# A change to a kernel

A Trainium2 kernel in Tile. Each change is traced through the code before it is run; then its result is given, and at the end why.

## The inputs

From the reference program:

~~~python
D_MODEL = 1024
BATCH = 1
SEQ = 512
DEPTH = 2
GRID_W = 64
CTX_LEN = 256
EPS = 1e-6
ROPE_BASE = 10000.0
ATTN_BLOCK = 128
A_HEADS = 4
A_DK = 128
A_DV = 128
A_WIDTH = A_HEADS * A_DK
HGRN_CHUNK = 16
B_HEADS = 4
B_HALF = 64
B_DV = 2 * B_HALF
B_WIDTH = B_HEADS * B_DV
EVEN_IN = 5 * A_WIDTH + 3 * B_WIDTH
C_HEADS = 16
C_KV_HEADS = 4
C_HEAD_DIM = 64
C_WINDOW = 128
ODD_IN = (C_HEADS + 2 * C_KV_HEADS) * C_HEAD_DIM
N_EXPERTS = 16
N_GROUPS = 4
EXPERTS_PER_GROUP = N_EXPERTS // N_GROUPS
TOP_K = 2
D_EXPERT = 1024
MOE_BLOCK = 128
N_EVEN = (DEPTH + 1) // 2
N_ODD = DEPTH // 2
kernel_name = 'hybrid_hgrn2_diffattn_swa_groupmoe_dit'
F32 = jnp.float32
_drawn_inputs = setup_inputs
def setup_inputs(seed: int = 0) -> dict:
    key = jax.random.key(seed)
    ks = jax.random.split(key, 24)
    d = D_MODEL
    nrm = jax.random.normal
    return {
        'x': nrm(ks[0], (BATCH, SEQ, d), F32),
        'c': nrm(ks[1], (BATCH, d), F32),
        'ctx': nrm(ks[2], (BATCH, CTX_LEN, d), F32),
        'c_ctx': nrm(ks[3], (d,), F32),
        'ada_w': nrm(ks[4], (DEPTH, d, 6 * d), F32) * (0.5 * d ** -0.5),
        'ada_b': nrm(ks[5], (DEPTH, 6 * d), F32) * 0.02,
        'norm_mix_g': 1.0 + 0.02 * nrm(ks[6], (DEPTH, d), F32),
        'norm_ffn_g': 1.0 + 0.02 * nrm(ks[7], (DEPTH, d), F32),
        'even_w_in': nrm(ks[8], (N_EVEN, d, EVEN_IN), F32) * d ** -0.5,
        'even_w_out': nrm(ks[9], (N_EVEN, A_WIDTH + B_WIDTH, d), F32) * (A_WIDTH + B_WIDTH) ** -0.5,
        'hgrn_lb_logits': 0.1 * nrm(ks[10], (DEPTH + 1, 2, A_WIDTH), F32),
        'hgrn_onorm_g': 1.0 + 0.02 * nrm(ks[11], (N_EVEN, A_DV), F32),
        'diff_lambda': 0.1 * nrm(ks[12], (N_EVEN, 4, B_HALF), F32),
        'diff_subln_g': 1.0 + 0.02 * nrm(ks[13], (N_EVEN, B_DV), F32),
        'odd_w_qkv': nrm(ks[14], (N_ODD, d, ODD_IN), F32) * d ** -0.5,
        'odd_w_out': nrm(ks[15], (N_ODD, C_HEADS * C_HEAD_DIM, d), F32) * (C_HEADS * C_HEAD_DIM) ** -0.5,
        'swa_sink': 0.5 * nrm(ks[16], (N_ODD, C_HEADS), F32),
        'router_w': nrm(ks[17], (d, N_EXPERTS), F32) * d ** -0.5,
        'router_b': 0.01 * nrm(ks[18], (N_EXPERTS,), F32),
        'moe_w_gate': nrm(ks[19], (DEPTH, N_EXPERTS, d, D_EXPERT), F32) * d ** -0.5,
        'moe_w_up': nrm(ks[20], (DEPTH, N_EXPERTS, d, D_EXPERT), F32) * d ** -0.5,
        'moe_w_down': nrm(ks[21], (DEPTH, N_EXPERTS, D_EXPERT, d), F32) * D_EXPERT ** -0.5,
        'final_norm_g': 1.0 + 0.02 * nrm(ks[22], (d,), F32),
    }
def setup_inputs(seed=0):
    import zlib
    import numpy as np
    out = dict(_drawn_inputs(seed))
    spreads = {}
    factors = {'norm_mix_g': 2.731,
     'hgrn_lb_logits': 8.0,
     'hgrn_onorm_g': 3.161,
     'diff_subln_g': 3.577,
     'swa_sink': 64.0,
     'final_norm_g': 8.117}
    for name, (base, spread) in spreads.items():
        noise = np.random.default_rng([zlib.crc32(name.encode()), seed]).standard_normal(out[name].shape)
        drawn = base * np.exp(spread * noise) if base else spread * noise
        out[name] = __import__('jax').numpy.asarray(drawn.astype(out[name].dtype))
    for name, factor in factors.items():
        out[name] = (out[name] * factor).astype(out[name].dtype)
    return out
~~~

## The kernel

This version passes the check below. Parts that the changes do not touch are left out, as marked.

~~~python
from contextlib import ExitStack
import numpy as np
import concourse.bass as bass
import concourse.tile as tile
from concourse import mybir
from concourse.bass import ds
FT = mybir.dt.float32
FR = mybir.dt.float32r
BF = mybir.dt.bfloat16
I32 = mybir.dt.int32
U8 = mybir.dt.uint8
AF = mybir.ActivationFunctionType
OP = mybir.AluOpType
AX = mybir.AxisListType
PSUM = bass.MemoryType.PSUM
DRAM = bass.MemoryType.DRAM
D = 1024
SEQ = 512
CTX = 256
NT = 6
NL = 4
EPS = 1e-6
NE = 16
OVMAX = 12
# ... lines 25 to 38 left out
def const_arrays():
# ... lines 40 to 85 left out
    masks = np.concatenate(m, 1).astype(np.float32)
    return np.concatenate(cols, 1).astype(np.float32), masks, off
def body(tc, a):
    nc = tc.nc
    V, S, G, T = nc.vector, nc.scalar, nc.gpsimd, nc.tensor
    off = const_arrays()[2]
    def row_bc(ap, n, offset=0):
        return bass.AP(tensor=ap.tensor, offset=ap.offset + offset, ap=[[0, 128], [1, n]])
    with ExitStack() as top:
        cp = top.enter_context(tc.tile_pool(name="const", bufs=1))
        dp = top.enter_context(tc.tile_pool(name="dram", bufs=1, space=DRAM))
        rawp = top.enter_context(tc.tile_pool(name="raw", bufs=4))
        wp = top.enter_context(tc.tile_pool(name="wp", bufs=5))
        ct = cp.tile([128, a["const"].shape[1]], FT, name="ct")
        S.dma_start(ct[:, :128], a["const"][:, :128])
        def C(k):
            return ct[:, off[k][0]:off[k][0] + off[k][1]]
        ident = C("ident")
        onesb = cp.tile([128, 128], BF, name="onesb")
        V.memset(onesb, 1.0)
        mhalf = cp.tile([128, 8], FT, name="mhalf")
        V.memset(mhalf, -0.5)
# ... lines 108 to 114 stand in the diff
            V.tensor_scalar(v, ss, 1.0 / width, EPS, OP.mult, OP.add)
            r = pool.tile([128, n], FT, name="rr")
            G.tensor_tensor(r, v, mhalf[:, :n], OP.pow)
            return r
        def load_raw(ap, pool=None):
            shape = list(ap.shape)
            n = int(np.prod(shape[1:]))
            raw = (pool or rawp).tile([128, 2048], FT, name="raw")
            v = raw[:, :n]
            if len(shape) == 3:
                v = v.rearrange("p (a b) -> p a b", a=shape[1])
                nc.sync.dma_start(v, ap)
            else:
                v = v.rearrange("p (a b c) -> p a b c", a=shape[1], b=shape[2])
                for i in range(shape[2]):
                    nc.sync.dma_start(v[:, :, i], ap[:, :, i])
            return v
        def split(raw):
            k, n = raw.shape[1], int(np.prod(raw.shape[2:]))
            step = min(k, 1024 // n)
            out = []
            for k0 in range(0, k, step):
                src = raw[:, k0:k0 + step]
                parts = []
                for x in ("wh", "wl"):
                    t = wp.tile([128, 1024], FR, name=x)[:, :step * n]
                    parts.append(t)
                if len(raw.shape) == 4:
                    v = [x.rearrange("p (k a b) -> p k a b", k=step, a=raw.shape[2]) for x in parts]
                else:
                    v = [x.rearrange("p (k a) -> p k a", k=step) for x in parts]
                S.activation(v[0], src, AF.Copy)
                V.tensor_sub(v[1], src, v[0].bitcast(FT))
                f = [x.rearrange("p (k a) -> p k a", k=step) for x in parts]
                out += [(f[0][:, i], f[1][:, i]) for i in range(step)]
            return out
        def finish(gen):
            while True:
                try:
                    next(gen)
                except StopIteration as e:
                    return e.value
        def mm3(o, xh, xl, wh, wl, start, stop):
            T.matmul(o, xh, wh, start=start, stop=False)
            T.matmul(o, xh, wl, start=False, stop=False)
            T.matmul(o, xl, wh, start=False, stop=stop)
        def conditioning():
            with tc.tile_pool(name="cnd", bufs=1) as p, tc.tile_pool(name="cndp", bufs=1, space=PSUM) as pp:
# ... lines 163 to 165 left out
                ps = pp.tile([128, 16], FT, name="ps")
# ... lines 167 to 171 left out
        def ada_group(pool, acc, li, grp, burst=2):
            w = a["ada_w"][li, :, 2048 * grp:2048 * grp + 2048].rearrange("(k p) n -> p k n", p=128)
            p0 = 0 if grp else 64
            gr = pool.tile([128, 512], FT, name="gr", bufs=1)
            br = gr[64 - p0:68 - p0]
            V.memset(gr[p0:p0 + 64], 0.0)
            G.dma_start(br, a["ada_b"][li, 2048 * grp:2048 * grp + 2048].rearrange("(i n) -> i n", i=4))
            if grp != 1:
                g = a["norm_ffn_g" if grp else "norm_mix_g"]
# ... lines 181 to 187 stand in the diff
                    ps = acc()
                if k == 0:
                    for i in range(4):
                        T.matmul(ps[32 * i:32 * i + 32], ident[64 - p0:68 - p0, 64 - p0 + i:65 - p0 + i].to_broadcast([4, 32]), br, start=True, stop=False,
                                 tile_position=(64 - p0, 32 * i))
                raw = raws.pop(0)
# ... lines 194 to 201 stand in the diff
                    elif grp == 1 or burst < 8:
                        S.activation(row, ps, AF.Copy)
                    if k < 7:
                        yield
            src = row if burst < 8 else ps
            if grp != 1:
                if src is ps:
                    S.activation(row[64 - p0:128 - p0], src[64 - p0:128 - p0], AF.Copy)
                V.scalar_tensor_tensor(row[p0:p0 + 64], src[p0:p0 + 64], 1.0, gr[p0:p0 + 64], OP.add, OP.mult)
# ... lines 211 to 214 left out
        def mod_bc(pool, li, part, v, name, bufs=None):
# ... lines 216 to 218 left out
        def normed(wk, x, out=None):
            ss = wk.tile([128, 1], FT, name="ss")
# ... lines 221 to 231 left out
                pt = pp.tile([128, 512], FT, name="acc").rearrange("p (a b) -> p a b", a=4)
# ... lines 233 to 244 left out
        def ada_first(pool, acc, li, burst=2):
            row = yield from ada_group(pool, acc, li, 0, burst)
            pt = acc()
            for b in range(4):
                T.transpose(pt[:, 128 * b:128 * b + 128], row[:, 128 * b:128 * b + 128], ident)
            modT = cp.tile([128, 16, 2], FT, name=f"modT{li}")
            V.tensor_copy(modT.rearrange("p (i b) v -> p i b v", i=4),
                          pt.rearrange("p (b i r) -> p i b r", b=4, i=4)[:, :, :, :2])
            return modT
        def rope(pool, dst, src, t, n):
            def hv(x):
                return x.rearrange("p (n a b c) -> p n a b c", n=n, a=2, b=2)
            cos = C("cos")[:, 64 * t:64 * t + 64]
            sin = C("sin")[:, 64 * t:64 * t + 64].rearrange("p (a b c) -> p a b c", a=2, b=2)
            t1 = pool.tile([128, 64 * n], FT, name="rp1", bufs=1)
            t2 = pool.tile([128, 64 * n], FT, name="rp2", bufs=1)
            V.tensor_mul(t1.rearrange("p (n c) -> p n c", n=n), src.rearrange("p (n c) -> p n c", n=n),
                         cos[:, None, :].to_broadcast([128, n, 64]))
            for b in range(2):
                V.tensor_mul(hv(t2)[:, :, :, b], hv(src)[:, :, :, 1 - b],
                             sin[:, None, :, b].to_broadcast([128, n, 2, 16]))
            V.tensor_add(dst, t1, t2)
        def stacked(pool, q, n):
            qv = q.rearrange("p (n d) -> p n d", n=n)
            qs = pool.tile([128, n, 2, 64], FR, name="qs2")
            S.activation(qs[:, :, 0], qv, AF.Copy)
            V.tensor_sub(qs[:, :, 1], qv, qs[:, :, 0].bitcast(FT))
            return qs.bitcast(FT)
        def doubled(pool, k, n, bufs=None):
            kv = k if len(k.shape) == 3 else k.rearrange("p (n d) -> p n d", n=n)
            kv = kv[:, :, None, :].to_broadcast([128, n, 2, 64])
            kh, kl = (pool.tile([128, n, 2, 64], FR, name=x, bufs=bufs) for x in ("kh2", "kl2"))
# ... lines 277 to 283 stand in the diff
                wc = es.enter_context(tc.tile_pool(name="ec", bufs=2))
# ... lines 285 to 293 stand in the diff
                    return pb.tile([128, 1024], FT, name="big")
                su = ExitStack()
                wu = su.enter_context(tc.tile_pool(name="esu", bufs=1))
                xk = su.enter_context(tc.tile_pool(name="x0", bufs=2))
                lr = wu.tile([24, 128], FT, name="lr", bufs=1)
# ... lines 299 to 308 stand in the diff
                    nc.sync.dma_start(x, x_src(t))
                    xs0.append(x)
                ada = ada_first(wu, acc, 0, 8)
                xT = xk.tile([128, 8, 768], FT, name="xT", bufs=1)
                for t in range(NT):
                    xn = normed(xk, xs0[t], xs0[t])
                    for q in range(2):
                        pt = acc()
                        for i in range(4):
                            T.transpose(pt[:, 128 * i:128 * i + 128], xn[:, 512 * q + 128 * i:512 * q + 128 * i + 128], ident)
# ... lines 319 to 324 left out
                lp = acc()
                T.transpose(lp[:, :24], lr, ident[:24, :24])
                lv = lp[:, :24].rearrange("p (l x) -> p x l", l=3)
                lx = hp.tile([128, 8], FT, name="lx")
                V.tensor_reduce(lx, lv, AX.X, OP.max)
                le = hp.tile([128, 8, 3], FT, name="le")
                V.tensor_tensor(le, lv, lx[:, :, None].to_broadcast([128, 8, 3]), OP.subtract)
                S.activation(le, le, AF.Exp)
                ls = hp.tile([128, 8], FT, name="ls")
                V.tensor_reduce(ls, le, AX.X, OP.add)
                V.reciprocal(ls, ls)
                lb = hp.tile([128, 8], FT, name="lb")
# ... lines 337 to 343 stand in the diff
                V.tensor_reduce(de, dm, AX.X, OP.add)
                S.activation(de, de, AF.Exp)
                nlam = hp.tile([128, 1], FT, name="nlam")
# ... lines 347 to 353 stand in the diff
                        if (k + v) % 2:
                            S.activation(h[:, sl], xT[:, k, sl], AF.Identity, scale=modT[:, 8 + k, v:v + 1], bias=modT[:, k, v:v + 1])
                        else:
# ... lines 357 to 421 stand in the diff
                    V.tensor_scalar(KB, fb, -1.0, 1.0, OP.mult, OP.add)
                    V.tensor_mul(QF, q, ff)
                    V.tensor_mul(QB, q, fb)
                    ks = wk.tile([128, 768], FT, name="ks", tag="km", bufs=1)
# ... lines 426 to 428 left out
                    def halves(key, query):
# ... lines 430 to 443 left out
                        km = wk.tile([128, 768], FT, name="km", tag="km", bufs=1)
# ... lines 445 to 468 left out
                    for K, tot, order in ((KF, tf, (4, 5, 0, 1, 2, 3)), (KB, tb, (5, 4, 3, 2, 1, 0))):
# ... lines 470 to 491 left out
                        st.append(ss_)
                        fill()
                    po = big()
                    for c in (4, 5, 0, 1, 2, 3):
                        sl = slice(128 * c, 128 * c + 128)
                        ops = [(sc[:, c], v[:, c])]
                        if c in st[0]:
                            ops.append((QF[:, sl], st[0][c]))
                        if c in st[1]:
# ... lines 501 to 536 stand in the diff
                        qk = ps[:, :256]
                    return [stacked(wk, qk[:, :128], 2), *doubled(wk, qk[:, 128:], 2)]
                def b_turn(parts, qT, kT, t):
                    sl = slice(128 * t, 128 * t + 128)
                    for m in range(2):
                        pt = acc()
                        for i, x in enumerate(parts):
                            T.transpose(pt[:, 128 * i:128 * i + 128], x[:, m].rearrange("p b d -> p (b d)"), ident)
                        S.activation(qT[:, m, sl], pt[:, :128], AF.Copy)
# ... lines 546 to 564 left out
                    ex = wk.tile([128, 2, 768], FT, name="ex")
# ... lines 566 to 585 left out
                def b_av(at, r, k0, n, vt, y):
                    po = acc()
                    nk = n // 128
                    for i in range(nk):
                        T.matmul(po[:, :128], at[:, 128 * i:128 * i + 128], vt[:, k0 // 128 + i],
                                 start=i == 0, stop=i == nk - 1)
                    o = wk.tile([128, 128], FT, name="ob")
                    S.activation(o, po[:, :128], AF.Copy, scale=r[:, 0:1])
                    sq = wc.tile([128, 128], FT, name="osq", bufs=1)
# ... lines 595 to 633 stand in the diff
                            return
                        if t == 0:
# ... lines 636 to 647 stand in the diff
                            return
                        if t == 0:
# ... lines 650 to 701 stand in the diff
                ws = [x for kh in range(2) for x in split(w_units(kh, cs))]
                for t in range(nt):
                    if t % NL == 0:
                        g1 = wk.tile([128, 512], FT, name="g1")
                        S.dma_start(g1, row_bc(MOD[li], 512, t // NL * 6 * D + 2 * D + 512 * c))
                    x_in(t, cs)
                    ps = acc()
                    for k, (wh, wl) in enumerate(ws):
                        if k % 4 == 0:
                            yh, yl = y_of(wk, t, k // 4)
                        mm3(ps, yh[:, k % 4], yl[:, k % 4], wh, wl, k == 0, k == 7)
                    d = wk.tile([128, 512], FT, name="d", bufs=1)
                    V.tensor_mul(d, ps, g1)
# ... lines 715 to 720 stand in the diff
                hp = es.enter_context(tc.tile_pool(name="qh", bufs=1))
                kk = hp.tile([128, NT, 256], FT, name="kk")
                vt = hp.tile([128, NT, 256], FT, name="vt")
                h1 = tc.alloc_tile_pool(name="h1", bufs=1, side="right")
                hh = h1.tile([128, 8, 768], FR, name="hh")
                hl = h1.tile([128, 8, 768], FR, name="hl")
                def proj(ws, t, pp):
                    ps = pp.tile([128, 512], FT, name="acc")
                    sl = slice(128 * t, 128 * t + 128)
# ... lines 730 to 734 left out
                with tc.tile_pool(name="qpp", bufs=4, space=PSUM) as pp:
                    with tc.tile_pool(name="qc", bufs=2) as wk:
                        ws = weights(2)
# ... lines 738 to 759 left out
                pv = es.enter_context(tc.tile_pool(name="qpv", bufs=1, space=PSUM))
# ... lines 761 to 773 left out
                def acc():
                    return pp.tile([128, 512], FT, name="acc")
# ... lines 776 to 817 left out
                    e = wk.tile([128, 640], FT, name="ex", bufs=8)
# ... lines 819 to 827 left out
                def spread(u):
                    pt = acc()
                    T.transpose(pt[:4, :128], soft[u][1], ident)
                    rt = wk.tile([4, 128], FT, name="rt", bufs=1)
                    S.activation(rt, pt[:4, :128], AF.Copy)
                    pr = acc()
                    for j in range(2):
                        T.matmul(pr[:, 128 * j:128 * j + 128], sel[:, j].rearrange("p a b -> p (a b)"), rt, start=True, stop=True)
# ... lines 836 to 845 stand in the diff
                queries(1)
                for i in range(4):
                    scores(0, i)
                for u in range(4 * NL):
                    G, t = divmod(u, NL)
# ... lines 851 to 853 left out
                    ex = soft[u][2]
                    po = pv.tile([128, 2, 128], FT, name="po")
# ... lines 856 to 884 left out
        def ffn(li, nt, xs, keep, project, after_project, before_loop):
# ... lines 886 to 891 left out
            with ExitStack() as es:
# ... lines 893 to 896 left out
                def acc():
                    return psum.tile([128, 512], FT, name="acc")
# ... lines 899 to 968 left out
                            sg = wk.tile([128, 512], FT, name="sg")
# ... lines 970 to 1031 left out
                with ExitStack() as rs:
# ... lines 1033 to 1064 left out
                        ss = hp.tile([128, 1], FT, name="ss")
# ... lines 1066 to 1077 left out
                    raw2 = tc.alloc_tile_pool(name=f"mr{li}", bufs=NRAW[li], side="right", reuse_waits="tile")
# ... lines 1079 to 1227 left out
                wk = es.enter_context(tc.tile_pool(name=f"mw{li}", bufs=2, reuse_waits="tile"))
# ... lines 1229 to 1241 left out
            def combine(t, wk):
                ys = []
# ... lines 1244 to 1250 left out
                V.tensor_add(xs[t], xs[t], ys[0])
# ... lines 1252 to 1255 left out
        def x_src(t):
            return xv[t] if t < NL else cv[t - NL]
        dbg = a.get("dbg")
        def dump(name, n):
# ... lines 1260 to 1279 stand in the diff
            def f(wk, t, q):
                yh = wk.tile([128, 4, 128], FR, name="yh")
                yl = wk.tile([128, 4, 128], FR, name="yl")
                src = yT[:, 4 * q:4 * q + 4, tiles(t)]
                S.activation(yh, src, AF.Copy)
# ... lines 1285 to 1296 stand in the diff
            yTp.append(tc.alloc_tile_pool(name="yT", bufs=1, side="right"))
            yTp.append(yTp[0].tile([128, 8, 512], FT, name="yT"))
            return yTp[1]
        odd_mixer(xs, combine0, modT1[0], yT_pool)
        w1 = a["odd_w_out"][0].rearrange("(k p) n -> p k n", p=128)
        combine1 = ffn(
            1, NL, xs, keep,
            lambda acc, wk: project_out(1, NL, lambda kh, cs: load_raw(w1[:, 4 * kh:4 * kh + 4, cs]), y_of(yTp[1]), lambda t, cs: None, xs, acc, wk),
            lambda: (dump("x1_1", NL), yTp[0].release()), lambda: None)
        with tc.tile_pool(name="fin", bufs=2) as wk:
            fg = wk.tile([128, D], FT, name="fg", bufs=1)
            S.dma_start(fg, row_bc(a["final_norm_g"], D))
            for t in range(NL):
                combine1(t, wk)
                ss = wk.tile([128, 1], FT, name="fss")
# ... lines 1312 to 1324 left out
    consts, masks, _ = const_arrays()
# ... lines 1326 to 1334 left out
~~~

## The check

Each version is built for the chip and then run in the instruction-level simulator with its race detector on. The run must end, and the outputs must be finite and agree with the reference within bounds. A version can fail by a data race, a semaphore race, a deadlock, NaN or inf, wrong values, a read of memory that it has not written, or a refusal by the build. The simulator fills memory that was never written with NaN and refuses most reads of bytes that still belong to an earlier tile. Tile gives a tile its slot at its first write; tiles of one tag take their slots in the order in which the code first writes them, while other ready work may be reordered; a deadlock over slots is found when the kernel is built.

## Change 1, to the kernel above

~~~diff
--- before.py
+++ after.py
@@ -108,7 +108,7 @@
         nbs = [sum(x[1]) for x in SLOTS]
         YD = dp.tile([(max(nbs) + OVMAX) * 128, D], FT, name="YD")
         YC = dp.tile([NT * 128, D], FT, name="YC")
-        QD = dp.tile([NT * 128, 384], FT, name="QD")
+        FD = dp.tile([128, 5 * 768], FT, name="FD")
         MOD = [dp.tile([2, 6 * D], FT, name=f"MOD{i}") for i in range(2)]
         def rstd_of(pool, ss, n, width):
             v = pool.tile([128, n], FT, name="rv")
@@ -181,7 +181,7 @@
                 for i in range(2):
                     G.dma_start(gr[p0 + 32 * i:p0 + 32 * i + 2], bass.AP(tensor=g.tensor, offset=g.offset + li * D + 512 * i,
                                                                          ap=[[0, 2], [1, 512]]))
-            raws = [load_raw(w[:, k:k + 1]) for k in range(2)]
+            raws = [load_raw(w[:, k:k + 1]) for k in range(min(burst, 4))]
             row = pool.tile([128, 512], FT, name="mrow", bufs=1)
             for k in range(8):
                 if k % burst == 0:
@@ -194,8 +194,9 @@
                 for i in range(4):
                     T.matmul(ps[32 * i:32 * i + 32], cT[:, k], raw[:, 0, 512 * i:512 * i + 512], start=k > 0 and k % burst == 0,
                              stop=k % burst == burst - 1, tile_position=(0, 32 * i))
-                if k < 6:
-                    raws.append(load_raw(w[:, k + 2:k + 3]))
+                ahead = k + min(burst, 4)
+                if ahead < 8:
+                    raws.append(load_raw(w[:, ahead:ahead + 1]))
                 if k % burst == burst - 1:
                     if k > burst:
                         V.tensor_add(row, row, ps)
@@ -277,7 +278,13 @@
             S.activation(kh, kv, AF.Copy)
             V.tensor_sub(kl, kv, kh.bitcast(FT))
             return kh.bitcast(FT), kl.bitcast(FT)
-        def even_mixer(out, modT1, xc_pool):
+        def y_parts(pool, pt, gain):
+            yh = pool.tile([128, 4, 128], FR, name="yh")
+            yl = pool.tile([128, 4, 128], FR, name="yl")
+            S.activation(yh, pt, AF.Copy, scale=gain)
+            V.scalar_tensor_tensor(yl, pt, gain, yh.bitcast(FT), OP.mult, OP.subtract)
+            return yh, yl
+        def even_mixer(modT1, streams):
             w_in = a["even_w_in"][0].rearrange("(k p) n -> p k n", p=128)
             with ExitStack() as es:
                 hp = es.enter_context(tc.tile_pool(name="eh", bufs=1))
@@ -285,9 +292,9 @@
                 h0 = tc.alloc_tile_pool(name="h0", bufs=1, side="right")
                 hh = h0.tile([128, 8, 768], FR, name="hh")
                 hl = h0.tile([128, 8, 768], FR, name="hl")
-                pa = ExitStack()
-                pp = pa.enter_context(tc.tile_pool(name="ep", bufs=4, space=PSUM))
-                pb = pa.enter_context(tc.tile_pool(name="epb", bufs=2, space=PSUM))
+                pq = ExitStack()
+                pp = pq.enter_context(tc.tile_pool(name="fp", bufs=5, space=PSUM))
+                pb = pq.enter_context(tc.tile_pool(name="fpb", bufs=1, space=PSUM))
                 def acc():
                     return pp.tile([128, 512], FT, name="acc")
                 def big():
@@ -299,10 +306,10 @@
                 S.dma_start(lr, a["hgrn_lb_logits"].rearrange("l d (h p) -> (l d h) p", p=128))
                 dl = wu.tile([128, 4, 64], FT, name="dl", bufs=1)
                 S.dma_start(dl.rearrange("p a b -> p (a b)"), row_bc(a["diff_lambda"], 256))
-                og = hp.tile([128, 128], FT, name="og")
-                S.dma_start(og, row_bc(a["hgrn_onorm_g"], 128))
-                sg = hp.tile([128, 128], FT, name="sgn")
-                S.dma_start(sg, row_bc(a["diff_subln_g"], 128))
+                gains = cp.tile([128, 2], FT, name="gains")
+                gr_ = wu.tile([2, 128], FT, name="gr_", bufs=1)
+                S.dma_start(gr_[0:1], a["hgrn_onorm_g"])
+                S.dma_start(gr_[1:2], a["diff_subln_g"])
                 xs0 = []
                 for t in range(NT):
                     x = xk.tile([128, D], FT, name="x", bufs=NT)
@@ -337,7 +344,9 @@
                 V.tensor_mul(lb, le[:, :, 0], ls)
                 oml = hp.tile([128, 8], FT, name="oml")
                 V.tensor_scalar(oml, lb, -1.0, 1.0, OP.mult, OP.add)
-                V.tensor_scalar(sg, sg, 0.8, None, OP.mult)
+                T.transpose(lp[:, 32:34], gr_, ident[:2, :2])
+                V.tensor_copy(gains, lp[:, 32:34])
+                V.tensor_scalar(gains[:, 1:2], gains[:, 1:2], 0.8, None, OP.mult)
                 dm = wu.tile([128, 2, 64], FT, name="dm", bufs=1)
                 V.tensor_mul(dm, dl[:, 0::2], dl[:, 1::2])
                 de = hp.tile([128, 2], FT, name="de")
@@ -347,7 +356,18 @@
                 V.tensor_sub(nlam, de[:, 1:2], de[:, 0:1])
                 V.tensor_scalar(nlam, nlam, 1.0, 0.2, OP.mult, OP.subtract)
                 modT = finish(ada)
-                ws0 = split(load_raw(w_in[:, :, 0:128]))
+                def b_weights(h):
+                    ws = []
+                    for kh in range(2):
+                        ap = w_in[:, 4 * kh:4 * kh + 4, 2560:4096].rearrange("p k (s c) -> p k s c", s=3)
+                        ws += split(load_raw(ap[:, :, :, 128 * h:128 * h + 128]))
+                    return ws
+                def b_product(ps, k, t, wh, wl):
+                    sl = slice(128 * t, 128 * t + 128)
+                    mm3(ps[:, :384], hh[:, k, sl], hl[:, k, sl], wh, wl, k == 0, k == 7)
+                wsb = {0: b_weights(0)}
+                nc.sync.dma_start(ct[:, 128:], a["const"][:, 128:])
+                first = [acc() for _ in range(4)]
                 for k in range(8):
                     h = xk.tile([128, 768], FT, name="hx")
                     for v, sl in ((0, slice(0, 512)), (1, slice(512, 768))):
@@ -357,65 +377,67 @@
                             V.tensor_scalar(h[:, sl], xT[:, k, sl], modT[:, 8 + k, v:v + 1], modT[:, k, v:v + 1], OP.mult, OP.add)
                     S.activation(hh[:, k], h, AF.Copy)
                     V.tensor_sub(hl[:, k], h, hh[:, k].bitcast(FT))
+                    for t, ps in enumerate(first):
+                        b_product(ps, k, t, *wsb[0][k])
                 su.close()
-                def out_norm(o, gain, y):
-                    sq = wc.tile([128, 128], FT, name="osq", bufs=1)
-                    ss = wc.tile([128, NT], FT, name="oss")
-                    for t in range(NT):
-                        S.activation(sq, o[:, t], AF.Square, accum_out=ss[:, t:t + 1])
-                    r = rstd_of(wc, ss, NT, 128)
-                    V.tensor_mul(y, o, r[:, :, None].to_broadcast([128, NT, 128]))
-                    V.tensor_mul(y, y, gain)
+                w_out = a["even_w_out"][0].rearrange("(k p) n -> p k n", p=128)
                 def store_y(y, col):
                     G.dma_start(YC[:, col:col + 128].rearrange("(t p) c -> p t c", p=128), y)
-                def a_proj(h, out):
-                    f = []
+                def a_proj(h, out, wk, spill=False):
+                    if not spill:
+                        out.extend(wk.tile([128, 768], FT, name=n) for n in ("f0", "f1", "f2"))
                     for m in range(3):
-                        ws = split(load_raw(w_in[:, :, 512 * m + 128 * h:512 * m + 128 * h + 128])) if h + m else ws0
-                        fx = wk.tile([128, 768], FT, name=f"f{m}")
-                        f.append(fx)
-                        halves = [slice(384 * s, 384 * s + 384) for s in range(2)]
-                        if h + m == 0:
-                            pss = [acc()[:, :384] for _ in range(2)]
+                        ws = split(load_raw(w_in[:, :, 512 * m + 128 * h:512 * m + 128 * h + 128]))
+                        for s in range(2):
+                            sl = slice(384 * s, 384 * s + 384)
+                            ps = acc()[:, :384]
                             for k, (wh, wl) in enumerate(ws):
-                                for ps, sl in zip(pss, halves):
-                                    mm3(ps, wh, wl, hh[:, k, sl], hl[:, k, sl], k == 0, k == 7)
-                        for s, sl in enumerate(halves):
-                            if h + m:
-                                ps = acc()[:, :384]
-                                for k, (wh, wl) in enumerate(ws):
-                                    mm3(ps, wh, wl, hh[:, k, sl], hl[:, k, sl], k == 0, k == 7)
-                            else:
-                                ps = pss[s]
+                                mm3(ps, wh, wl, hh[:, k, sl], hl[:, k, sl], k == 0, k == 7)
                             yield
-                            S.activation(fx[:, sl], ps, AF.Sigmoid)
+                            f = wk.tile([128, 384], FT, name="sp") if spill else out[m][:, sl]
+                            S.activation(f, ps, AF.Sigmoid)
                             if m == 0:
-                                V.scalar_tensor_tensor(fx[:, sl], ps, 128.0 ** -0.5, fx[:, sl], OP.mult, OP.mult)
+                                V.scalar_tensor_tensor(f, ps, 128.0 ** -0.5, f, OP.mult, OP.mult)
                             else:
                                 i = 4 * (m - 1) + h
-                                V.tensor_scalar(fx[:, sl], fx[:, sl], oml[:, i:i + 1], lb[:, i:i + 1], OP.mult, OP.add)
+                                V.tensor_scalar(f, f, oml[:, i:i + 1], lb[:, i:i + 1], OP.mult, OP.add)
+                            if spill:
+                                G.dma_start(FD[:, 768 * m + 384 * s:768 * m + 384 * s + 384], f)
                     ws = []
                     for kh in range(2):
                         ap = w_in[:, 4 * kh:4 * kh + 4, 1536:2560].rearrange("p k (s c) -> p k s c", s=2)
                         ws += split(load_raw(ap[:, :, :, 128 * h:128 * h + 128]))
-                    v = wk.tile([128, NT, 128], FT, name="iv")
-                    g = wk.tile([128, NT, 128], FT, name="gv")
+                    if not spill:
+                        out.extend(wk.tile([128, NT, 128], FT, name=n) for n in ("iv", "gv"))
                     for t in range(NT):
                         ps = acc()
                         sl = slice(128 * t, 128 * t + 128)
                         for k, (wh, wl) in enumerate(ws):
                             mm3(ps[:, :256], hh[:, k, sl], hl[:, k, sl], wh, wl, k == 0, k == 7)
                         yield
-                        S.activation(v[:, t], ps[:, :128], AF.Copy)
-                        S.activation(g[:, t], ps[:, 128:256], AF.Sigmoid)
-                        V.tensor_mul(g[:, t], g[:, t], ps[:, 128:256])
-                    V.tensor_mul(g, g, og[:, None, :].to_broadcast([128, NT, 128]))
-                    out.extend([f[0], f[1], f[2], v, g])
+                        if spill:
+                            x = wk.tile([128, 384], FT, name="sp")
+                            v, g = x[:, :128], x[:, 128:256]
+                        else:
+                            v, g = out[3][:, t], out[4][:, t]
+                        S.activation(v, ps[:, :128], AF.Copy)
+                        S.activation(g, ps[:, 128:256], AF.Sigmoid)
+                        V.tensor_mul(g, g, ps[:, 128:256])
+                        if spill:
+                            G.dma_start(FD[:, 2304 + 256 * t:2560 + 256 * t], x[:, :256])
+                def a_fetch(out, wk):
+                    out.extend(wk.tile([128, 768], FT, name=n) for n in ("f0", "f1", "f2"))
+                    out.extend(wk.tile([128, NT, 128], FT, name=n) for n in ("iv", "gv"))
+                    for i, x in enumerate(out):
+                        if i < 3:
+                            S.dma_start(x, FD[:, 768 * i:768 * i + 768])
+                        else:
+                            S.dma_start(x, FD[:, 2304:].rearrange("p (t s c) -> p s t c", s=2, c=128)[:, i - 3])
                 def level_ap(ar, plane, h, c=None):
                     base = ar[:, plane, 64 * (c or 0):64 * (c or 0) + 1]
                     dims = [[2 * h, (384 if c is None else 32) // h], [768 + h, 2], [1, h]]
                     return bass.AP(tensor=ar.tensor, offset=base.offset, ap=[list(ar.ap[0])] + dims)
-                def hgrn(h, q, ff, fb, v, g, fill):
+                def hgrn(h, q, ff, fb, v, g, y, fill, wk):
                     ar = wk.tile([128, 4, 768], FT, name="ar", bufs=1)
                     KF, KB, QB, QF = (ar[:, i] for i in range(4))
                     V.tensor_scalar(KF, ff, -1.0, 1.0, OP.mult, OP.add)
@@ -501,36 +523,17 @@
                             ops.append((QB[:, sl], st[1][c]))
                         for i, (l, r) in enumerate(ops):
                             T.matmul(po[:, sl], l, r, start=i == 0, stop=i == len(ops) - 1)
-                    y = wc.tile([128, NT, 128], FT, name="ya", bufs=1)
-                    out_norm(po[:, :768].rearrange("p (c t) -> p c t", c=NT), g, y)
-                    store_y(y, 128 * h)
-                def b_weights(h):
-                    ws = []
-                    for kh in range(2):
-                        ap = w_in[:, 4 * kh:4 * kh + 4, 2560:4096].rearrange("p k (s c) -> p k s c", s=3)
-                        ws += split(load_raw(ap[:, :, :, 128 * h:128 * h + 128]))
-                    return ws
-                def b_proj(ws, t):
-                    ps = acc()
-                    sl = slice(128 * t, 128 * t + 128)
-                    for k, (wh, wl) in enumerate(ws):
-                        mm3(ps[:, :384], hh[:, k, sl], hl[:, k, sl], wh, wl, k == 0, k == 7)
-                    return ps
-                def b_early():
-                    ws = b_weights(0)
+                    o = po[:, :768].rearrange("p (c t) -> p c t", c=NT)
+                    sq = wc.tile([128, 128], FT, name="osq", bufs=1)
+                    ss = wc.tile([128, NT], FT, name="oss")
                     for t in range(NT):
-                        ps = b_proj(ws, t)
-                        yield
-                        x = wk.tile([128, 384], FT, name="bq")
-                        if t < NL:
-                            S.activation(x[:, 256:], ps[:, 256:384], AF.Copy)
-                            rope(wk, x[:, :256], ps[:, :256], t, 4)
-                        else:
-                            S.activation(x, ps[:, :384], AF.Copy)
-                        G.dma_start(QD[128 * t:128 * t + 128, :], x)
-                def b_parts(ps, vt, t, rotated):
+                        S.activation(sq, o[:, t], AF.Square, accum_out=ss[:, t:t + 1])
+                    r = rstd_of(wc, ss, NT, 128)
+                    for t in range(NT):
+                        V.scalar_tensor_tensor(y[:, t], o[:, t], r[:, t:t + 1], g[:, t], OP.mult, OP.mult)
+                def b_parts(ps, vt, t):
                     S.activation(vt[:, t], ps[:, 256:384], AF.Copy)
-                    if t < NL and not rotated:
+                    if t < NL:
                         qk = wk.tile([128, 256], FT, name="qk", bufs=1)
                         rope(wk, qk, ps[:, :256], t, 4)
                     else:
@@ -595,39 +598,32 @@
                     ss = wk.tile([128, 1], FT, name="oss")
                     S.activation(sq, o, AF.Square, accum_out=ss)
                     rs = rstd_of(wk, ss, 1, 128)
-                    V.scalar_tensor_tensor(y, o, rs[:, 0:1], sg, OP.mult, OP.mult)
-                with tc.tile_pool(name="ea", bufs=2, reuse_waits="tile") as wk:
-                    nxt = []
-                    finish(a_proj(0, nxt))
-                    masks = hp.tile([128, 6, 64], U8, name="masks")
-                    S.dma_start(ct[:, 128:], a["const"][:, 128:])
-                    mf = wk.tile([128, 384], FT, name="mf", tag="km", bufs=1)
-                    S.dma_start(mf, a["masks"])
-                    V.tensor_copy(masks.rearrange("p a b -> p (a b)"), mf)
-                    id64 = hp.tile([128, 64], FT, name="id64")
-                    V.tensor_add(id64, ident[:, :64], ident[:, 64:])
-                    z = wk.tile([128, 256], FT, name="z", bufs=1)
-                    G.memset(z, 0.0)
-                    for i in range(min(nbs), max(nbs) + OVMAX):
-                        G.dma_start(YD[128 * i:128 * i + 128, :].rearrange("p (a b) -> p a b", a=4), z[:, None, :].to_broadcast([128, 4, 256]))
-                    for h in range(4):
-                        cur, nxt = nxt, []
-                        gen = a_proj(h + 1, nxt) if h < 3 else b_early()
-                        def fill():
-                            next(gen, None)
-                        hgrn(h, *cur, fill)
-                        finish(gen)
-                pa.close()
-                pp = es.enter_context(tc.tile_pool(name="fp", bufs=5, space=PSUM))
-                pb = es.enter_context(tc.tile_pool(name="fpb", bufs=1, space=PSUM))
+                    V.tensor_scalar(y, o, rs[:, 0:1], None, OP.mult)
+                def b_out(xs, x_in, acc, wo):
+                    ws = [split(load_raw(w_out[:, 4:8, 512 * c:512 * c + 512])) for c in range(2)]
+                    for t in range(NT):
+                        if t % NL == 0:
+                            g1 = wo.tile([128, D], FT, name="g1", bufs=1)
+                            S.dma_start(g1, row_bc(MOD[0], D, t // NL * 6 * D + 2 * D))
+                        yr = wo.tile([128, 512], FT, name="yr")
+                        S.dma_start(yr, YC[128 * t:128 * t + 128, 512:])
+                        x_in(t)
+                        pt = acc().rearrange("p (a b) -> p a b", a=4)
+                        for i in range(4):
+                            T.transpose(pt[:, i], yr[:, 128 * i:128 * i + 128], ident)
+                        yh, yl = y_parts(wo, pt, gains[:, 1:2])
+                        for c in range(2):
+                            ps = acc()
+                            for k, (wh, wl) in enumerate(ws[c]):
+                                mm3(ps, yh[:, k], yl[:, k], wh, wl, k == 0, k == 3)
+                            yield
+                            cs = slice(512 * c, 512 * c + 512)
+                            d = wo.tile([128, 512], FT, name="d", bufs=1)
+                            V.tensor_mul(d, ps, g1[:, cs])
+                            V.tensor_add(xs[t][:, cs], d, xs[t][:, cs])
                 with tc.tile_pool(name="eb", bufs=2, reuse_waits="tile") as wk:
-                    wsb, vts, qTs, kTs, parts, ys = {}, {}, {}, {}, {}, {}
+                    vts, qTs, kTs, parts, ys = {}, {}, {}, {}, {}
                     last = 4 * NT
-                    def ada_all():
-                        for grp in (1, 2):
-                            yield from ada_group(wk, acc, 0, grp)
-                        modT1.append((yield from ada_first(wk, acc, 1)))
-                    ada = ada_all()
                     def proj(j):
                         h, t = divmod(j, NT)
                         if j >= last:
@@ -636,12 +632,13 @@
                             if h:
                                 wsb[h] = b_weights(h)
                             vts[h] = wk.tile([128, NT, 128], FT, name="bv")
-                        if h:
-                            ps = b_proj(wsb[h], t)
+                        if j < 4:
+                            ps = first[j]
                         else:
-                            ps = wk.tile([128, 384], FT, name="bq", tag="ex")
-                            S.dma_start(ps, QD[128 * t:128 * t + 128, :])
-                        parts[j] = b_parts(ps, vts[h], t, h == 0)
+                            ps = acc()
+                            for k, w in enumerate(wsb[h]):
+                                b_product(ps, k, t, *w)
+                        parts[j] = b_parts(ps, vts[h], t)
                     def turn(j):
                         h, t = divmod(j, NT)
                         if j >= last:
@@ -650,52 +647,72 @@
                             qTs[h] = wk.tile([128, 2, 768], FR, name="qT")
                             kTs[h] = wk.tile([128, 2, 2, 768], FR, name="kT")
                         b_turn(parts.pop(j), qTs[h], kTs[h], t)
+                    z = wk.tile([128, 256], FT, name="z", bufs=1)
+                    G.memset(z, 0.0)
+                    for i in range(min(nbs), max(nbs) + OVMAX):
+                        G.dma_start(YD[128 * i:128 * i + 128, :].rearrange("p (a b) -> p a b", a=4), z[:, None, :].to_broadcast([128, 4, 256]))
                     proj(0)
                     for j in range(1, NT + 1):
                         proj(j)
                         turn(j - 1)
-                        next(ada, None)
+                    gen = a_proj(0, None, wk, True)
                     nxt = b_scores(qTs[0], kTs[0], 0)
                     for j in range(last):
                         h, t = divmod(j, NT)
                         if t == 0:
                             ys[h] = wc.tile([128, NT, 128], FT, name="ya", bufs=1)
-                        if j == last - 7:
-                            h0.release()
-                            xc_pool()
-                            yp = tc.alloc_tile_pool(name="yp", bufs=1, side="right")
-                            yT = yp.tile([128, 8, 768], FT, name="yT")
-                            out.extend([yp, yT])
-                            yrp = tc.alloc_tile_pool(name="yrp", bufs=2, side="right")
-                        if j == last - 1:
-                            finish(ada)
                         at = b_at(*nxt)
                         turn(j + NT)
                         if j + 1 < last:
                             h_, t_ = divmod(j + 1, NT)
                             nxt = b_scores(qTs[h_], kTs[h_], t_)
-                        if t < NT - 1:
+                        if j + NT + 1 >= last:
+                            next(gen, None)
+                            next(gen, None)
+                        elif t < NT - 1:
                             proj(j + NT + 1)
-                        if h == 3:
-                            next(ada, None)
-                            yr = yrp.tile([128, 896], FT, name="yr")
-                            S.dma_start(yr, YC[128 * t:128 * t + 128, :896])
-                            for q, n in ((0, 4), (1, 3)):
-                                pt = acc()
-                                for i in range(n):
-                                    T.transpose(pt[:, 128 * i:128 * i + 128], yr[:, 512 * q + 128 * i:512 * q + 128 * i + 128], ident)
-                                S.activation(yT[:, 4 * q:4 * q + n, 128 * t:128 * t + 128],
-                                             pt[:, :128 * n].rearrange("p (a b) -> p a b", a=n), AF.Copy)
                         b_av(*at, vts[h], ys[h][:, t])
                         if t == NT - 1:
                             proj(j + NT + 1)
-                            if h < 3:
-                                store_y(ys[h], 512 + 128 * h)
-                        if h == 3:
-                            pt = acc()
-                            T.transpose(pt[:, :128], ys[h][:, t], ident)
-                            V.tensor_copy(yT[:, 7, 128 * t:128 * t + 128], pt[:, :128])
-                    yrp.release()
+                            store_y(ys[h], 512 + 128 * h)
+                    finish(gen)
+                pq.close()
+                pp = es.enter_context(tc.tile_pool(name="ep", bufs=4, space=PSUM))
+                pb = es.enter_context(tc.tile_pool(name="epb", bufs=2, space=PSUM))
+                with tc.tile_pool(name="ea", bufs=2, reuse_waits="tile") as wk:
+                    masks = hp.tile([128, 6, 64], U8, name="masks")
+                    mf = wk.tile([128, 384], FT, name="mf", tag="km", bufs=1)
+                    S.dma_start(mf, a["masks"])
+                    V.tensor_copy(masks.rearrange("p a b -> p (a b)"), mf)
+                    id64 = hp.tile([128, 64], FT, name="id64")
+                    V.tensor_add(id64, ident[:, :64], ident[:, 64:])
+                    def ada_all():
+                        for grp in (1, 2):
+                            yield from ada_group(wk, acc, 0, grp)
+                        modT1.append((yield from ada_first(wk, acc, 1)))
+                    ada = ada_all()
+                    nxt = []
+                    a_fetch(nxt, wk)
+                    for h in range(4):
+                        cur, nxt = nxt, []
+                        if h < 3:
+                            y = wc.tile([128, NT, 128], FT, name="ya", bufs=1)
+                            gen = a_proj(h + 1, nxt, wk)
+                        else:
+                            finish(ada)
+                            h0.release()
+                            xs, x_in = streams()
+                            wo = tc.alloc_tile_pool(name="wo", bufs=2, side="right")
+                            y = wo.tile([128, NT, 128], FT, name="y3", bufs=1)
+                            gen = b_out(xs, x_in, acc, wo)
+                        def fill():
+                            next(gen, None)
+                            next(ada, None)
+                        hgrn(h, *cur, y, fill, wk)
+                        if h < 3:
+                            store_y(y, 128 * h)
+                        finish(gen)
+                return wo, y, gains
         def project_out(li, nt, w_units, y_of, x_in, xs, acc, wk):
             for c in range(2):
                 cs = slice(512 * c, 512 * c + 512)
@@ -715,6 +732,34 @@
                     V.tensor_add(xs[t][:, cs], d, xs[t][:, cs])
                     if c:
                         yield t
+        def a_out(wo, y3, gain, xs, acc, wk):
+            w = a["even_w_out"][0].rearrange("(k p) n -> p k n", p=128)
+            ws = [split(load_raw(w[:, :4, 512 * c:512 * c + 512])) for c in range(2)]
+            def begin(t):
+                yr = wo.tile([128, 512], FT, name="yr")
+                S.dma_start(yr[:, :384], YC[128 * t:128 * t + 128, :384])
+                pt = acc().rearrange("p (a b) -> p a b", a=4)
+                for i in range(3):
+                    T.transpose(pt[:, i], yr[:, 128 * i:128 * i + 128], ident)
+                T.transpose(pt[:, 3], y3[:, t], ident)
+                return y_parts(wk, pt, gain)
+            nxt = begin(0)
+            for t in range(NT):
+                yh, yl = nxt
+                if t + 1 < NT:
+                    nxt = begin(t + 1)
+                if t % NL == 0:
+                    g1 = wo.tile([128, D], FT, name="g1", bufs=1)
+                    S.dma_start(g1, row_bc(MOD[0], D, t // NL * 6 * D + 2 * D))
+                for c in range(2):
+                    cs = slice(512 * c, 512 * c + 512)
+                    ps = acc()
+                    for k, (wh, wl) in enumerate(ws[c]):
+                        mm3(ps, yh[:, k], yl[:, k], wh, wl, k == 0, k == 3)
+                    d = wk.tile([128, 512], FT, name="d", bufs=1)
+                    V.tensor_mul(d, ps, g1[:, cs])
+                    V.tensor_add(xs[t][:, cs], d, xs[t][:, cs])
+                yield t
         def odd_mixer(xs, combine, modT, yT_pool):
             w = a["odd_w_qkv"][0].rearrange("(k p) n -> p k n", p=128)
             with ExitStack() as es:
@@ -836,10 +881,7 @@
                     rb = wk.tile([128, 256], FT, name="rb", bufs=1)
                     S.activation(rb, pr[:, :256], AF.Copy)
                     return rb
-                def ada_all():
-                    for grp in (1, 2):
-                        yield from ada_group(wk, acc, 1, grp)
-                ada = ada_all()
+                ada = ada_group(wk, acc, 1, 2)
                 keys(0, 0)
                 keys(0, 1)
                 queries(0)
@@ -1260,20 +1302,17 @@
             if dbg is not None and name in dbg:
                 for t in range(n):
                     nc.sync.dma_start(dbg[name][128 * t:128 * t + 128, :], xs[t])
-        modT1, y0, xcp, yTp, raws = [], [], [], [], []
+        modT1, xcp, yTp = [], [], []
         xs = [None] * NT
-        def xc_pool():
+        def streams():
+            xp = tc.alloc_tile_pool(name="xs", bufs=1, side="right")
+            top.callback(xp.release)
             xcp.append(tc.alloc_tile_pool(name="xc", bufs=1, side="right"))
-            for t in range(NL, NT):
-                xs[t] = xcp[0].tile([128, D], FT, name=f"xs{t}")
-        even_mixer(y0, modT1, xc_pool)
-        yp, yT0 = y0
-        xp = top.enter_context(tc.tile_pool(name="xs", bufs=1))
-        for t in range(NL):
-            xs[t] = xp.tile([128, D], FT, name=f"xs{t}")
+            for t in range(NT):
+                xs[t] = (xp if t < NL else xcp[0]).tile([128, D], FT, name=f"xs{t}")
+            return xs, lambda t: S.dma_start(xs[t], x_src(t))
+        wo, y3, gains = even_mixer(modT1, streams)
         keep = top.enter_context(tc.tile_pool(name="keep", bufs=1))
-        def x_in0(t, cs):
-            S.dma_start(xs[t][:, cs], x_src(t)[:, cs])
         def tiles(t):
             return slice(128 * t, 128 * t + 128)
         def y_of(yT):
@@ -1285,12 +1324,8 @@
                 V.tensor_sub(yl, src, yh.bitcast(FT))
                 return yh, yl
             return f
-        w0 = a["even_w_out"][0].rearrange("(k p) n -> p k n", p=128)
-        combine0 = ffn(
-            0, NT, xs, keep,
-            lambda acc, wk: project_out(0, NT, lambda kh, cs: load_raw(w0[:, 4 * kh:4 * kh + 4, cs]),
-                                        y_of(yT0), x_in0, xs, acc, wk),
-            lambda: (dump("x1_0", NT), yp.release()), lambda: None)
+        combine0 = ffn(0, NT, xs, keep, lambda acc, wk: a_out(wo, y3, gains[:, 0:1], xs, acc, wk),
+                       lambda: (dump("x1_0", NT), wo.release()), lambda: None)
         def yT_pool():
             dump("x2_0", NT)
             xcp[0].release()
~~~

### Trace

1. Hunks in order.
 - QD goes, FD [128, 3840] in DRAM comes.
 - `ada_group` preloads `min(burst, 4)` raw tiles (tag "raw", 4 slots) and loads ahead by the same distance.
 - `y_parts` is new, with tags yh and yl.
 - `even_mixer` gets a new signature. PSUM pools fp/fpb (5 banks plus one 3-bank tile) come first.
 - og and sgn become `gains` [128, 2], filled by a transpose into `lp[:, 32:34]`.
 - `b_weights(0)`, `first` (4 accumulators) and `b_product` enter the setup loop over k.
 - `a_proj` gains a spill mode into FD, and `a_fetch` reads it back.
 - `hgrn` takes y and wk, and the gain leaves its output norm.
 - `b_early` and the QD path go; `b_out` is new.
 - The B loop now runs before the A loop. `ada_all` of the even mixer moves into pool "ea".
 - `a_out` is new.
 - In `odd_mixer`, `ada_all` becomes `ada_group(wk, acc, 1, 2)`.
 - `streams` allocates xs and xc, and `even_mixer` then wo, on the right side. The wiring of `combine0` changes.

2. Raw slots. With burst 8, `raws` holds k=0..3, which is four slots. At k=0 one is popped and read by the matmuls, then `ahead = 4` is loaded and waits for raw 0. At k=3, 7 is loaded; at k=4, ahead is 8 and nothing is loaded. With burst 2, two are held and two remain for `split(load_raw(...))`, which frees each after its two reads. No cycle arises.

3. Gains. `gr_` rows 0 and 1 are both written by DMA from [1, 128] inputs. `T.transpose(lp[:, 32:34], gr_, ident[:2, :2])` gives [128, 2]. It lands beside columns 0..23 of the same bank, already read by the two V operations on `lv`. Does a start in that bank harm them? The Trainium skill's PSUM page says `first_mm` clears bits and not data, and nothing accumulates there. `V.tensor_copy(gains, lp[:, 32:34])` writes all of gains before any use. Closed.

4. `first`. Four tiles of "acc" are four banks, one accumulation group each, k=0..7, so one group's start cannot clear another's bits. The fifth bank stays free. `proj(0)` evacuates first[0], `proj(1)` first[1], and `turn(0)` takes an acc. `proj(4)` uses a new acc with `wsb[0]`. Both pools together take 5 + 3 = 8 banks; later 4 + 4 = 8. They fit.

5. Weight slots, 5 each of wh and wl. `b_weights`: n = 384, step = 2, so 2 tiles per kh and 4 in all. `proj(6)` creates `wsb[1]` after `proj(5)`, the last reader of `wsb[0]`. `a_proj` needs 1 tile, later 2. `b_out` holds 4 (n = 512, step 2, two c), while `ada` was finished before it. No cycle over wp.

6. B loop. j=0: `turn(6)`, `proj(7)`. j=5: `proj(12)` after `b_av`, so bv of head 0 is free for head 2. j=16: `proj(23)`. j=17: 24 >= 24, so `next(gen)` twice, and the final `proj(24)` returns. j=23: `turn(29)` returns. All six tiles of every head are projected. `store_y` now runs for h=0..3 and writes YC columns 512..1023, which `b_out` reads.

7. FD. Spill writes `768 * m + 384 * s` up to 2304, then `2304 + 256 * t` with t=5 ending at 3840. `a_fetch` reads 768i for i=0..2, then the view (t s c) with s=0 as v and s=1 as g. Both agree with what was written, after `finish(gen)`.

8. Gain algebra. Old A output: o·r·g·og per column. New: `V.scalar_tensor_tensor(y[:, t], o[:, t], r[:, t:t + 1], g[:, t], ...)`, then og per partition after the transpose, where the partition is the column within a head. Operands are one PSUM and one SBUF tensor, which is legal. B: 0.8·subln likewise through `gains[:, 1:2]`. `a_out` reads YC columns 0..383 from heads 0..2 and `y3` for head 3, with w rows k=0..3; `b_out` uses k=4..7. All eight row blocks are covered once.

9. Right side. `h0.release()` follows `finish(gen)` of head 3's projection. h0 was 2 · 8 · 768 · 4 = 49152 bytes. New: xs 16384, xc 8192, and wo with y3 3072, g1 4096, yr 4096, yh and yl 8192, d 2048 = 21504; the sum is 46080. It fits in the freed room. Order of release is wo, then xc, then xs at the end: a stack.

10. Modulation rows. MOD[li] has 6·D = 6144 columns, and `2048 * grp` divides them into groups 0, 1 and 2. Who computes each?
 - Layer 0: `ada_first(wu, acc, 0, 8)` is group 0; the even `ada_all` does 1 and 2 for layer 0, and `finish(ada)` precedes `b_out`'s read of MOD[0] at 2·D.
 - Layer 1: `ada_first(wk, acc, 1)` calls `ada_group(pool, acc, li, 0, burst)`, group 0.
 - Then `odd_mixer`: the old `for grp in (1, 2): yield from ada_group(wk, acc, 1, grp)` became `ada = ada_group(wk, acc, 1, 2)`, group 2 only.
 Is group 1 of layer 1 made anywhere else in the diff? The even `ada_all` has `ada_group(wk, acc, 0, grp)` with li = 0, and neither `a_out`, `b_out`, `streams` nor the `combine0` call has such a call. The left-out lines are unchanged, and the earlier version computed that group in the removed loop. Columns 2048..4095 of MOD[1] thus have no printed writer.

11. Reader of those columns. `combine1` still calls `project_out(1, NL, ...)`, which runs `S.dma_start(g1, row_bc(MOD[li], 512, t // NL * 6 * D + 2 * D + 512 * c))`. For t=0, c=0 this is columns 2048..2559 of row 0, inside the missing group. MOD[1] is a DRAM tile allocated once, so the bytes were never written and hold the simulator's NaN. `V.tensor_mul(d, ps, g1)` and the add to `xs[t]` would carry NaN onward. The fault is in program content and does not depend on schedule.

12. Remaining places. ada tiles "gr" and "mrow" live in the ea pool with bufs=1, and the groups are sequential. The closure `acc` reads the rebound `pp`, so `ada` and `b_out` use the ep banks. `ct[:, 128:]` is loaded before `rope` reads cos. masks and id64 are made before the first `hgrn`. Nothing there fails.

13. Weighing. The even mixer's rearrangement holds in every count made. The certain fault is the dropped group 1 of layer 1: the gate DMA of the last output projection reads DRAM that nothing wrote. The forecast is that this unwritten read is met first; NaN in the products would be its consequence, and a report under that name is the nearest alternative. The left-out lines could hide another writer, but that would have been a duplicate in the passing version.

Verdict before the run: it reads memory that it has not written, or goes out of bounds (chance of passing: 4 in 100).

### Result

The version produced NaN or inf.

~~~text
NonfiniteError: MOD1_76 has 65536 nan elements, 100%
~~~

## Trying a fix

Step 10 found this fault and step 11 its reader: `MOD[1]` is the DRAM tile `MOD1` of the message, and `row_bc(MOD[li], 512, ...)` reads 128 · 512 = 65536 elements, all in group 1. The repair must write that group, so `ada_all` returns to `odd_mixer`, whose unprinted driving lines are unchanged.

~~~diff
--- before.py
+++ after.py
@@ -882,5 +882,8 @@
                     S.activation(rb, pr[:, :256], AF.Copy)
                     return rb
-                ada = ada_group(wk, acc, 1, 2)
+                def ada_all():
+                    for grp in (1, 2):
+                        yield from ada_group(wk, acc, 1, grp)
+                ada = ada_all()
                 keys(0, 0)
                 keys(0, 1)
~~~

Groups 1 and 2 of layer 1 are again made in `odd_mixer`, so columns 2048 to 4095 of `MOD[1]` are written before `project_out` reads them. The unchanged left-out lines drove both groups in the passing version, and the tiles and tags stay the same, so no space is added. The message comes from a late read, hence the even mixer has already run. What may still be hidden is a wrong value or a race in the rearranged outputs or the final layer. Chance of passing: 88 in 100.

The patched version passed the check.

The run confirms that with both groups back in `odd_mixer` the check passes; the version was not run on a chip. The patch cures the fault and gives up only the narrowing to group 2. That the left-out lines drive both groups was inferred from the earlier pass. The forecast's "hence the even mixer has already run" does not follow from the read's late place in the code alone: ready work may be reordered, and the message gives no time. No other place to mend shows in the printed code.

## Why change 1 failed

The DRAM tile `MOD[1]` is allocated once and holds only what some instruction stores in it; in the simulator the rest is NaN. Before the change the loop over groups 1 and 2 in `odd_mixer` filled the gate columns. The store itself is left out, so its place inside `ada_group` is inferred. A chip would be harmed too (not run): the gate would be whatever bytes the DRAM held, with no error that the code would raise.

The trace in hindsight. The cause was right; the reported form was not the one ranked first. Step 10 decided it by assigning groups 0, 1 and 2 of each layer, and step 11 named the reader. Step 13 expected the report of an unwritten read and ranked NaN second, in "NaN in the products would be its consequence"; the run reports NaN in the DRAM tile itself. Recounted and sound: 46080 bytes in step 9, 8 banks in both phases in step 4, FD's end at 3840 in step 7. Step 2 miscounts in "frees each after its two reads": `split` reads a raw tile twice per piece, so a tile cut into two pieces, as in `b_weights` and `b_out`, is read four times; the conclusion does not change. Step 1 is wrong in "the gain leaves its output norm": the factor `og` leaves `a_proj`, while `hgrn` still multiplies by `g` in its norm; step 8 has the algebra right. Step 10 rested on left-out lines for the store to MOD. The patched version keeps every other hunk and passed, so no fault in the matters of steps 2 to 9 and 12 showed in the simulator.

To carry over. When a change moves or narrows a generator loop that fills slices of a DRAM tile, list which call fills each slice for each layer, and match every later read's column range to one of them.
